# A change to a kernel

A Trainium2 kernel in raw Bass for eight cores. Each change is traced through the code before it is run; then its result is given, and at the end why.

## The inputs

From the reference program:

~~~python
D_MODEL = 2048
BATCH = 4
SEQ = 2048
DEPTH = 1
DEC_BATCH = 128
DEC_SEQ = 1
PAST_LEN = 16384
GLA_HEADS = 4
GLA_DK = 128
GLA_DV = 256
GLA_QK = GLA_HEADS * GLA_DK
GLA_V = GLA_HEADS * GLA_DV
GLA_GATE_RANK = 16
GLA_GATE_NORM = 16.0
RET_HEADS = 4
RET_DK = 256
RET_DV = 256
RET_QK = RET_HEADS * RET_DK
RET_V = RET_HEADS * RET_DV
ROPE_BASE = 10000.0
CHUNK = 64
EPS = 1e-6
D_FF = -(-8 * D_MODEL // (3 * 256)) * 256
SPLITS = (GLA_QK, GLA_QK, GLA_V, GLA_GATE_RANK, GLA_V, RET_QK, RET_QK, RET_V, RET_V, 2 * D_MODEL)
IN_WIDTH = sum(SPLITS)
def setup_inputs(seed: int = 0) -> dict:
    key = jax.random.key(seed)
    ks = jax.random.split(key, 20)
    nrm = lambda k, shape, s: jax.random.normal(k, shape, jnp.float32) * s
    gain = lambda k, shape: 1.0 + 0.01 * jax.random.normal(k, shape, jnp.float32)
    return {
        "x_prompt": nrm(ks[0], (BATCH, SEQ, D_MODEL), 1.0),
        "x_sample": nrm(ks[1], (DEC_BATCH, DEC_SEQ, D_MODEL), 1.0),
        "state_gla": nrm(ks[2], (DEPTH, DEC_BATCH, GLA_HEADS, GLA_DK, GLA_DV), 0.5),
        "state_ret": nrm(ks[3], (DEPTH, DEC_BATCH, RET_HEADS, RET_DK, RET_DV), 0.5),
        "norm_mix": gain(ks[4], (DEPTH, D_MODEL)),
        "w_in": nrm(ks[5], (DEPTH, D_MODEL, IN_WIDTH), D_MODEL ** -0.5),
        "w_gla_gate_up": nrm(ks[6], (DEPTH, GLA_GATE_RANK, GLA_QK), GLA_GATE_RANK ** -0.5),
        "b_gla_gate": nrm(ks[7], (DEPTH, GLA_QK), 0.1),
        "gla_norm_w": gain(ks[8], (DEPTH, GLA_DV)),
        "w_gla_up": nrm(ks[9], (DEPTH, GLA_V, D_MODEL), GLA_V ** -0.5),
        "ret_norm_w": gain(ks[10], (DEPTH, RET_DV)),
        "w_ret_up": nrm(ks[11], (DEPTH, RET_V, D_MODEL), RET_V ** -0.5),
        "w_out": nrm(ks[12], (DEPTH, D_MODEL, D_MODEL), D_MODEL ** -0.5),
        "norm_ffn": gain(ks[13], (DEPTH, D_MODEL)),
        "w_ffn_gate": nrm(ks[14], (DEPTH, D_MODEL, D_FF), D_MODEL ** -0.5),
        "w_ffn_up": nrm(ks[15], (DEPTH, D_MODEL, D_FF), D_MODEL ** -0.5),
        "w_ffn_down": nrm(ks[16], (DEPTH, D_FF, D_MODEL), D_FF ** -0.5),
        "norm_final": gain(ks[17], (D_MODEL,)),
    }
~~~

## The kernel

This version passes the check below. Parts that the changes do not touch are left out, as marked.

~~~python
import contextlib
import math
import numpy as np
import concourse.bass as bass
import concourse.mybir as mybir
from concourse.bass_utils import run_bass_kernel_spmd
F32 = mybir.dt.float32
BF16 = mybir.dt.bfloat16
AF = mybir.ActivationFunctionType
ALU = mybir.AluOpType
D = 2048
KT = 16
NS = 16
T_OWN = 1040
T_PRE = 1024
DFF = 5632
QA, KA, VA, GD, GA, QB, KB, VB, GB, MG = 0, 512, 1024, 2048, 2064, 3088, 4112, 5136, 6160, 7184
# ... lines 18 to 29 stand in the diff
        self.eng = eng
        self.seen = {}
    def wait_ge(self, sem, value):
        if value > self.seen.get(sem.name, 0):
            self.seen[sem.name] = value
            self.eng.wait_ge(sem, value)
class Count:
    def __init__(self, sem):
        self.sem = sem
        self.n = 0
    def mark(self, ins):
        ins.then_inc(self.sem, 1)
        self.n += 1
        return self.n
class GroupTable:
    def __init__(self):
        self.no, self.bank, self.use = {}, {}, {}
        self.used = [0] * 8
        self.rot = 0
    def add(self, key, banks):
        b = banks[self.rot % len(banks)]
        self.rot += 1
        self.no[key], self.bank[key], self.use[key] = len(self.no), b, self.used[b]
        self.used[b] += 1
class SlabTable:
    def __init__(self):
        self.slot, self.due, self.before, self.last = {}, {}, {}, {}
        self.order = []
        self.count = [0] * 4
        self.holder = [None] * 4
    def add(self, key, pieces):
# ... lines 61 to 65 left out
def unit_order(k):
# ... lines 67 to 83 left out
    done = 0
    for i, item in enumerate(dense):
# ... lines 86 to 88 left out
        done = upto
    if k % 8 == 7:
        out += steps_of(k)
    return out
def steps_of(k):
    p = UNITS[k][0]
    att = [("att", k, c, s) for c in range(8) for s in ((0, 1, 2) if p else (1, 2))]
    smp = [("smp", k, j) for j in range(NS + 4)] if p else []
    out = []
# ... lines 98 to 103 stand in the diff
    three, eight = (0, 1, 2), tuple(range(8))
    def slab(key, pieces):
        st.add(key, pieces)
        return key
    def group(key, banks, *slabs):
        gt.add(key, banks)
        for s in slabs:
            st.last[s] = gt.no[key]
# ... lines 112 to 146 left out
    for nt in range(16):
        slab(("MA", nt), 2)
        slab(("MU", nt), 2)
        for b in range(3):
            for q in ("ga", "gb"):
                group(("M", nt, b, q), eight, ("MA", nt))
            for q in ("ua", "ub"):
# ... lines 154 to 169 stand in the diff
            slab(("FU", f, j), 1)
            for q in range(2 if j < 5 else 1):
                for b in range(3):
                    group(("FG", f, j, q, b), eight, ("FG", f, j))
# ... lines 174 to 190 stand in the diff
    def din(n, s):
# ... lines 192 to 205 stand in the diff
    A = es.enter_context(nc.sbuf_tensor("arena", [128, NA], F32))
    AB = A.bitcast(BF16)
    ps = [es.enter_context(nc.psum_tensor("ps%d" % i, [128, 512], F32)) for i in range(8)]
    def Fv(off, n):
        return A[:, off // 4: off // 4 + n]
    def Hv(off, n):
        return AB[:, off // 2: off // 2 + n]
# ... lines 213 to 215 left out
    O_SML = 39424
    O_ONES = 40448
    O_GDT = 40960
    O_HT = 43072
    R0 = 76352
    W = R0 + 12288
# ... lines 222 to 230 left out
    O_OSTS = W + 73728
    O_ATM = [W + 73984 + i * 256 for i in range(2)]
    O_KTK = [W + 74496 + i * 512 for i in range(2)]
    O_U = [W + 75520 + i * 2048 for i in range(2)]
    O_ON = [W + 79616, W + 80128, W + 88320]
    O_OSB = [W + 80640, W + 81664, W + 88832]
    O_JNK2 = W + 82688
# ... lines 238 to 247 stand in the diff
    CMASK = CST[:, C_CM:C_CM + 128]
    IDB = Hv(O_IDB, 128)
    WGU = Hv(O_WGU, 512)
    SML = Fv(O_SML, 256)
    NEGB = SML[:, 0:4]; EPSC = SML[:, 4:5]; LNQ = SML[:, 5:6]
    SC = [SML[:, 16 + i * 8: 24 + i * 8] for i in range(10)]
    ELAST = [SML[:, 96 + 8 * i: 104 + 8 * i] for i in range(3)]
    EGS = [SML[:, 128 + 16 * i: 144 + 16 * i] for i in range(3)]
    ONES = Fv(O_ONES, 128)
    GDT = Hv(O_GDT, T_OWN)
    HT = Hv(O_HT, 16 * T_OWN).rearrange("p (k t) -> p k t", k=16)
    OT = Hv(O_OT, 16 * T_OWN).rearrange("p (k t) -> p k t", k=16)
    MT = Hv(O_MT, 16 * T_OWN).rearrange("p (k t) -> p k t", k=16)
# ... lines 261 to 267 stand in the diff
    S2 = [Fv(o, 9 * 256).rearrange("p (c e) -> p c e", c=9) for o in O_S2]
    SCR = [Fv(o, T_OWN) for o in O_SCR]
    SBF = Hv(O_SBF, 512)
    S0 = [Fv(o, 256) for o in O_S0]
    SN = [Fv(o, 256) for o in O_SN]
    SNB = [Hv(o, 256) for o in O_SNB]
    VM = [Hv(o, 256) for o in O_VM]
    KST = Hv(O_KST, 256)
    OSTS = Fv(O_OSTS, 32)
    ATM = [Hv(o, 128) for o in O_ATM]
    KTK = [Hv(o, 256) for o in O_KTK]
    U = [Fv(o, 512) for o in O_U]
    ON = [Hv(o, 256) for o in O_ON]
# ... lines 281 to 291 stand in the diff
    n_rot, n_e, n_o = len(rot_no), len(e_no), len(o_no)
    S = {}
    def sem(name):
# ... lines 295 to 303 stand in the diff
    state_out = sem("state_out"); y_out = sem("y_out")
    gemm_done = sem("gemm_done")
    emptied = [sem("emptied%d" % i) for i in range(8)]
    consts_ready = sem("consts_ready")
    x_rstd = sem("x_rstd"); xn_ready = sem("xn_ready")
    scores_done = sem("scores_done"); mask_done = sem("mask_done"); o_done = sem("o_done")
    ktr_done = sem("ktr_done"); ktk_ready = sem("ktk_ready"); kv_done = sem("kv_done")
    u_ready = sem("u_ready"); state_ready = sem("state_ready"); sbf_ready = sem("sbf_ready")
    osb_ready = sem("osb_ready"); mean_ready = sem("mean_ready"); ssq_ready = sem("ssq_ready")
    rstd_ready = sem("rstd_ready"); on_ready = sem("on_ready"); ont_done = sem("ont_done"); ot_ready = sem("ot_ready")
    rot_ready = sem("rot_ready"); cs_used = sem("cs_used")
    cumsum_ready = sem("cumsum_ready"); e_log = sem("e_log"); e_ready = sem("e_ready")
# ... lines 316 to 322 stand in the diff
    def own_no(k, c):
        return 8 * (k - 8) + c
    def smp_no(k, t, dt):
        p, br, h = UNITS[k]
        q = k - 8
        return (16 * 2 * q if q <= 4 else 128 + 16 * (q - 4)) + (2 * t + dt if br else t)
    def sbf_no(k, c):
# ... lines 330 to 345 left out
    def _(pe):
        w = Waits(pe)
        def begin(key):
            w.wait_ge(emptied[gt.bank[key]], gt.use[key])
            return ps[gt.bank[key]]
# ... lines 351 to 353 left out
        def emptied_of(key):
            w.wait_ge(emptied[gt.bank[key]], gt.use[key] + 1)
        def transposes(p, t, i):
            t0, t1 = TILES[min(p, 1)][t]
            n = t1 - t0
            xn = (XN if p < 2 else XN2)[i % 2]
            w.wait_ge(xn_ready, i + 1)
            for g in range(4):
                o = begin(("N", p, t, g))
                for j in range(4):
                    kt = g * 4 + j
                    ins = pe.matmul(o[:, j * 128: j * 128 + n], lhsT=xn[0:n, kt * 128:(kt + 1) * 128], rhs=IDB[0:n, 0:n], start=True, stop=True)
                ins.then_inc(gemm_done, 1)
        def att(k, c, s):
# ... lines 368 to 380 left out
            if s == 0:
                w.wait_ge(mask_done, a)
                w.wait_ge(ktk_ready, n)
                for dt in range(nd):
                    ins = pe.matmul(ps[3][:, 0:128], lhsT=KTt[hb][:, dt, c0:c1], rhs=QT[hb][:, dt, c0:c1], start=dt == 0, stop=dt == nd - 1)
                ins.then_inc(scores_done, 1)
            elif s == 1:
                if p:
# ... lines 389 to 393 left out
                    for dt in range(nd):
                        ins = pe.matmul(ps[4][:, 0:256], lhsT=QT[hb][:, dt, c0:c1], rhs=SBF[:, dt * 256:(dt + 1) * 256], start=False, stop=dt == nd - 1)
# ... lines 396 to 398 left out
                for dt in range(nd):
                    ins = pe.matmul(ps[3][:, 128 + dt * 128: 256 + dt * 128], lhsT=KTt[hb][:, dt, c0:c1], rhs=IDB, start=True, stop=True)
# ... lines 401 to 434 left out
        def smp(k, j):
# ... lines 436 to 439 left out
            if j == 0:
                w.wait_ge(sn_ready, smp_no(k, 0, 0))
                for dt in range(nd):
                    ins = pe.matmul(ps[7][0:16, dt * 128:(dt + 1) * 128], lhsT=KTt[hb][:, dt, 1024:1040], rhs=IDB, start=True, stop=True)
                ins.then_inc(kst_done, 1)
            elif j <= NS:
# ... lines 446 to 451 left out
                for dt in range(nd):
                    ins = pe.matmul(ps[7][:, dt * 256:(dt + 1) * 256], lhsT=KST[0:16, dt * 128:(dt + 1) * 128], rhs=VM[t % 2][0:16, :], start=True, stop=True)
# ... lines 454 to 456 left out
            elif j == NS + 2:
                w.wait_ge(osts_ready, q + 1)
                b4_free(o_no[(k, "s")], w)
                for ec in range(2):
                    ins = pe.matmul(ps[4][0:16, ec * 128:(ec + 1) * 128], lhsT=OSTS[:, ec * 16:(ec + 1) * 16], rhs=IDF, start=True, stop=True)
# ... lines 462 to 464 left out
        def fm(key, wv, c0, m, t0, t1):
            o = begin(key)[0:m, 0:t1 - t0]
            for kt in range(KT):
                ins = pe.matmul(o, lhsT=wv[:, kt, c0:c0 + m], rhs=HT[:, kt, t0:t1], start=kt == 0, stop=kt == KT - 1)
# ... lines 469 to 471 left out
        for p in (0, 1):
# ... lines 473 to 481 left out
            for k in range(8 * p, 8 * p + 8):
                br, h = UNITS[k][1:]
                for it in unit_order(k):
                    if it[0] == "rot":
                        t0, t1 = BLOCKS[p][it[2]]
                        wv = slab((it[1], k), 4096).rearrange("p (k n) -> p k n", k=KT)
                        for dt in (0, 1):
                            fm(("rot", k, it[1], it[2], dt), wv, dt * 128, 128, t0, t1)
                    elif it[0] == "gla":
                        t0, t1 = BLOCKS[p][it[2]]
                        wv = slab(("QK", k), 4096).rearrange("p (k n) -> p k n", k=KT)
                        fm(("gla", k, it[1], it[2]), wv, 0 if it[1] == "Q" else 128, 128, t0, t1)
                    elif it[0] == "E":
                        w.wait_ge(wgu_in, 16)
                        for b, (t0, t1) in enumerate(BLOCKS[p]):
                            emptied_of(("GD", p, b))
                            o = begin(("E", p, it[1], b))[:, 0:t1 - t0]
                            pe.matmul(o, lhsT=WGU[0:16, it[1] * 128:(it[1] + 1) * 128], rhs=GDT[0:16, t0:t1], start=True, stop=True).then_inc(gemm_done, 1)
                    elif it[0] in ("V", "S"):
                        t0, t1 = TILES[p][it[1]]
                        wv = slab((it[0], k), 4096).rearrange("p (k n) -> p k n", k=KT)
                        o = begin((it[0], k, it[1]))[0:t1 - t0, 0:256]
                        for kt in range(KT):
                            ins = pe.matmul(o, lhsT=HT[:, kt, t0:t1], rhs=wv[:, kt, :], start=kt == 0, stop=kt == KT - 1)
                        ins.then_inc(gemm_done, 1)
                    elif it[0] == "att":
                        att(it[1], it[2], it[3])
                    else:
                        smp(it[1], it[2])
        w.wait_ge(ot_ready, n_o)
        w.wait_ge(osb_ready, len(ret_no)); w.wait_ge(on_ready, n_o); w.wait_ge(u_ready, 128); w.wait_ge(sn_ready, smp_no(15, 15, 0) + 1); w.wait_ge(ktk_ready, 128); w.wait_ge(mask_done, 64)
# ... lines 513 to 519 stand in the diff
                    o = begin(("M", nt, b, q))[:, 0:t1 - t0]
# ... lines 521 to 567 stand in the diff
        own = Count(act_own)
        def gemm(key):
            w.wait_ge(gemm_done, gt.no[key] + 1)
            return ps[gt.bank[key]]
        def norm(i, xin, n, xn):
            sc = SC[i % 4]
            v = own.mark(act.activation(out=xn[0:n, :], in_=xin[0:n, :], func=AF.Square, accum_out=sc[0:n, 2:3]))
            w.wait_ge(act_own, v)
# ... lines 576 to 587 stand in the diff
            w.wait_ge(o_done, o + 1)
            o_ps = ps[4][0:n, 0:256]
            w.wait_ge(ssq_ready, o)
            if br == 0:
                act.activation(out=JNK2[0:n, :], in_=o_ps, func=AF.Square, accum_out=sc[0:n, 2:3]).then_inc(ssq_ready, 1)
            else:
                w.wait_ge(on_ready, o - 2)
                act.activation(out=OSB[o % 3][0:n, :], in_=o_ps, func=AF.Identity, accum_out=sc[0:n, 2:3]).then_inc(osb_ready, 1)
                w.wait_ge(mean_ready, ret_no[o] + 1)
                act.activation(out=JNK2[0:n, :], in_=OSB[o % 3][0:n, :], func=AF.Square, bias=sc[0:n, 3:4], accum_out=sc[0:n, 2:3]).then_inc(ssq_ready, 1)
            w.wait_ge(ssq_ready, o + 1)
            v = own.mark(act.activation(out=sc[0:n, 0:1], in_=sc[0:n, 2:3], func=AF.Ln, scale=1.0 / 256, bias=EPSC[0:n, :]))
            w.wait_ge(act_own, v)
            act.activation(out=sc[0:n, 1:2], in_=sc[0:n, 0:1], func=AF.Exp, scale=-0.5).then_inc(rstd_ready, 1)
# ... lines 602 to 627 left out
        def smp(k, j):
# ... lines 629 to 634 left out
            elif j <= NS:
                t = j - 1
                for dt in range(nd):
# ... lines 638 to 642 left out
                    dst = rs[t, h, dt * 128:(dt + 1) * 128, :] if br else gs[t, h]
# ... lines 644 to 653 left out
        for p in (0, 1):
# ... lines 655 to 667 left out
            for k in range(8 * p, 8 * p + 8):
                br, h = UNITS[k][1:]
                for it in unit_order(k):
# ... lines 671 to 694 left out
                    elif it[0] == "V":
                        t0, t1 = TILES[p][it[1]]
                        key = ("V", k, it[1])
                        act.activation(out=VS[k % 2][0:t1 - t0, it[1], :], in_=gemm(key)[0:t1 - t0, 0:256], func=AF.Copy).then_inc(emptied[gt.bank[key]], 1)
                    elif it[0] == "S":
# ... lines 700 to 704 left out
                        if i2 >= 2:
                            pk = ("S", 8 + (i2 - 2) // 9, (i2 - 2) % 9)
                            w.wait_ge(emptied[gt.bank[pk]], gt.use[pk] + 1)
                        v = own.mark(act.activation(out=th, in_=o, func=AF.Exp, scale=-1.0))
                        w.wait_ge(act_own, v)
                        v = own.mark(act.activation(out=th, in_=th, func=AF.Ln, bias=1.0))
                        w.wait_ge(act_own, v)
                        act.activation(out=th, in_=th, func=AF.Exp, scale=-1.0).then_inc(silu_sig, 1)
                    elif it[0] == "att":
                        att(it[1], it[2], it[3])
                    elif it[0] == "smp":
# ... lines 716 to 773 stand in the diff
        own = Count(dve_own)
        def gemm(key):
            w.wait_ge(gemm_done, gt.no[key] + 1)
            return ps[gt.bank[key]]
        def scale_rows(out, in0, scalar):
            return dve.tensor_scalar(out=out, in0=in0, scalar1=scalar, scalar2=0.0, op0=ALU.mult, op1=ALU.add)
        def norm(i, p, t, xin, xn, nwc):
            t0, t1 = TILES[min(p, 1)][t]
            n = t1 - t0
            w.wait_ge(x_rstd, i + 1)
            scale_rows(xn[0:n, :], xin[0:n, :], SC[i % 4][0:n, 1:2]).then_inc(xn_ready, 1)
            for g in range(4):
                key = ("N", p, t, g)
                o = gemm(key)
                dve.tensor_tensor(out=HT[:, g * 4:(g + 1) * 4, t0:t1], in0=o[:, :].rearrange("p (a b) -> p a b", a=4)[:, :, 0:n],
                                  in1=CST[:, nwc + g * 4: nwc + (g + 1) * 4].unsqueeze(2).broadcast_to([128, 4, n]), op=ALU.mult).then_inc(emptied[gt.bank[key]], 1)
        def rot(k, q, b):
# ... lines 791 to 794 left out
            col = C_DQ if q == "Q" else C_DK
            dst = (QT if q == "Q" else KTt)[k % 2]
# ... lines 797 to 839 left out
        def post(o, k, n, t0, t1):
            p, br, h = UNITS[k]
            nwc = C_RENW if br else C_GANW
# ... lines 843 to 908 left out
        for p in (0, 1):
# ... lines 910 to 912 left out
            for k in range(8 * p, 8 * p + 8):
                br, h = UNITS[k][1:]
                for it in unit_order(k):
                    if it[0] == "rot":
                        rot(k, it[1], it[2])
                    elif it[0] == "gla":
# ... lines 919 to 922 left out
                        dst, tab = (QT, SCR[2]) if it[1] == "Q" else (KTt, SCR[3])
                        dve.tensor_tensor(out=dst[k % 2][:, 0, t0:t1], in0=gemm(key)[:, 0:t1 - t0], in1=tab[:, t0:t1], op=ALU.mult).then_inc(emptied[gt.bank[key]], 1)
                    elif it[0] == "E":
# ... lines 926 to 930 left out
                        for c in range(8):
                            ins = dve.tensor_tensor_scan(out=SCR[1][:, c * 128:(c + 1) * 128], data0=ONES[:, 0:128], data1=SCR[0][:, c * 128:(c + 1) * 128],
                                                         initial=0.0, op0=ALU.mult, op1=ALU.add)
                        ins.then_inc(cumsum_ready, 1)
                    elif it[0] == "S":
                        n = TILES[p][it[1]][1] - TILES[p][it[1]][0]
                        key = ("S", k, it[1])
                        i2 = 9 * (k - 8) + it[1]
                        w.wait_ge(silu_sig, i2 + 1)
                        dve.tensor_tensor(out=S2[k % 2][0:n, it[1], :], in0=gemm(key)[0:n, 0:256], in1=TH[i2 % 2][0:n, :], op=ALU.mult).then_inc(emptied[gt.bank[key]], 1)
                    elif it[0] == "att":
                        att(it[1], it[2], it[3])
                    elif it[0] == "smp":
# ... lines 944 to 1013 stand in the diff
        pool.dma_start(out=WGU[0:16, :], in_=w_gup).then_inc(wgu_in, 16)
        def cols(src, c0, n, kt):
            return src[:, c0:c0 + n].rearrange("(k p) n -> p k n", p=128)
        for key in st.order:
            s = st.slot[key]
            if st.before[key] is not None:
                w.wait_ge(gemm_done, st.last[st.before[key]] + 1)
            name = key[0]
            if name in ("GD", "Q", "K", "V", "S"):
# ... lines 1023 to 1027 left out
                pool.dma_start(out=v, in_=cols(w_in, base, n, KT)).then_inc(ring_in[s], 16)
            elif name == "QK":
                h = UNITS[key[1]][2]
                v = RING[s].rearrange("p (k n) -> p k n", k=KT)
                pool.dma_start(out=v[:, :, 0:128], in_=cols(w_in, QA + h * 128, 128, KT)).then_inc(ring_in[s], 16)
                pool.dma_start(out=v[:, :, 128:256], in_=cols(w_in, KA + h * 128, 128, KT)).then_inc(ring_in[s], 16)
# ... lines 1034 to 1052 left out
    def _(sp):
        w = Waits(sp)
        sp.dma_start(out=CST, in_=cst).then_inc(const_in, 16)
        i = 0
        for p in (0, 1):
            src = xo if p else xp
# ... lines 1059 to 1062 left out
            for k in range(8 * p, 8 * p + 8):
                for it in unit_order(k):
                    if it[0] == "rot":
# ... lines 1066 to 1068 left out
                        if p and r == rot_no[(8, "Q", 0)]:
                            w.wait_ge(emptied[gt.bank[("gla", 7, "K", 1)]], gt.use[("gla", 7, "K", 1)] + 1)
# ... lines 1071 to 1073 left out
                    elif it[0] == "smp" and 1 <= it[2] <= NS:
                        br, h = UNITS[it[1]][1:]
                        t = it[2] - 1
                        for dt in range(2 if br else 1):
# ... lines 1078 to 1080 left out
                            sp.dma_start(out=S0[j % 4], in_=src_).then_inc(s0_in[j % 4], 16)
                    elif it[0] == "att" and p and it[2] == 7 and it[3] == 2:
                        br, h = UNITS[it[1]][1:]
                        w.wait_ge(state_ready, chunk_no(it[1], 7) + 1)
                        if br == 0:
                            sp.dma_start(out=gp[h], in_=state(br, h)).then_inc(state_out, 16)
                        else:
                            sp.dma_start(out=rp[h].rearrange("(d p) e -> p d e", p=128), in_=state(br, h).rearrange("p (d e) -> p d e", d=2)).then_inc(state_out, 16)
        n_smp = smp_no(15, 15, 0) + 1
# ... lines 1090 to 1105 stand in the diff
def _consts():
    ident = np.eye(128, dtype=np.float32)
    jj = np.arange(128)
    cmask = (jj[:, None] <= jj[None, :]).astype(np.float32)
    dq = np.zeros((128, 4, 128), np.float32)
    dk = np.zeros((128, 4, 128), np.float32)
    for h in range(4):
        dq[:, h, :] = np.exp((jj + 1) * _LG[h])[None, :]
        dk[:, h, :] = (np.exp(-(jj + 1) * _LG[h]) / 16.0)[None, :]
    return ident, cmask, dq.reshape(128, 512), dk.reshape(128, 512)
def _rope(pos):
    half = 128
    inv = (np.float32(10000.0) ** (-(np.arange(half, dtype=np.float32) / np.float32(half)))).astype(np.float32)
    ang = pos.astype(np.float32)[None, :] * inv[:, None]
    return np.stack([np.cos(ang), np.sin(ang)], axis=1).astype(np.float32)
def kernel(x_prompt, x_sample, state_gla, state_ret, norm_mix, w_in, w_gla_gate_up, b_gla_gate,
# ... lines 1122 to 1129 left out
    col = lambda v: np.ascontiguousarray(f(v).reshape(-1, 128).T)
    cst = np.zeros((128, NCST), np.float32)
    cst[:, C_ID:C_ID + 128] = ident
    cst[:, C_CM:C_CM + 128] = cmask
    cst[:, C_DQ:C_DQ + 512] = dq
    cst[:, C_DK:C_DK + 512] = dk
    cst[:, C_NMIX:C_NMIX + 16] = col(norm_mix[0])
    cst[:, C_NFFN:C_NFFN + 16] = col(norm_ffn[0])
# ... lines 1138 to 1148 stand in the diff
    for c in range(8):
        b, half = c // 2, c % 2
        xo = np.concatenate([x_prompt[b, half * 1024:(half + 1) * 1024], x_sample[c * NS:(c + 1) * NS, 0]], axis=0)
# ... lines 1152 to 1158 stand in the diff
        in_maps.append(m)
    res = run_bass_kernel_spmd(nc, in_maps, core_ids=list(range(8)))
    R = res.results
    y_prompt = np.zeros((4, 2048, D), np.float32)
    y_sample = np.zeros((128, 1, D), np.float32)
    gla_p = np.zeros((1, 4, 4, 128, 256), np.float32)
    ret_p = np.zeros((1, 4, 4, 256, 256), np.float32)
    gla_s = np.zeros((1, 128, 4, 128, 256), np.float32)
# ... lines 1167 to 1174 stand in the diff
        gla_s[0, c * NS:(c + 1) * NS] = R[c]["gs"]
        ret_s[0, c * NS:(c + 1) * NS] = R[c]["rs"]
    return (y_prompt, y_sample, gla_p, ret_p, gla_s, ret_s)
~~~

## The check

Each version is built for the chip and then run in the instruction-level simulator with its race detector on. The run must end, and the outputs must be finite and agree with the reference within bounds. A version can fail by a data race, a semaphore race, a deadlock, NaN or inf, wrong values, a read of memory that it has not written, or a refusal by the build. The simulator fills memory that was never written with NaN and refuses most reads of bytes that still belong to an earlier tile.

## Change 1, to the kernel above

~~~diff
--- before.py
+++ after.py
@@ -18,12 +18,13 @@
 IN_W = 11280
 EPS = 1e-6
 NCST = 1344
-C_ID, C_CM, C_DQ, C_DK, C_NMIX, C_NFFN, C_BG, C_GANW, C_RENW = 0, 128, 256, 768, 1280, 1296, 1312, 1316, 1318
+C_ID, C_CM, C_DQ, C_DK, C_NMIX, C_NFFN, C_BG, C_GANW, C_RENW, C_NFIN = 0, 128, 256, 768, 1280, 1296, 1312, 1316, 1318, 1320
 _LG = np.log1p(-np.exp(np.linspace(math.log(1.0 / 32), math.log(1.0 / 512), 4))).astype(np.float32).astype(np.float64)
 GAMMA = [float(np.exp(_LG[h])) for h in range(4)]
 G128 = [float(np.exp(128.0 * _LG[h])) for h in range(4)]
 BLOCKS = ([(0, 512), (512, 1024)], [(0, 512), (512, 1024), (1024, 1040)])
 TILES = ([(i * 128, (i + 1) * 128) for i in range(8)], [(i * 128, (i + 1) * 128) for i in range(8)] + [(1024, 1040)])
+FB = [(0, 348), (348, 694), (694, 1040)]
 UNITS = [(p, br, h) for p in (0, 1) for br in (1, 0) for h in range(4)]
 class Waits:
     def __init__(self, eng):
@@ -98,6 +99,8 @@
     for i in range(max(len(att), len(smp))):
         out += att[i:i + 1] + smp[i:i + 1]
     return out
+def column_order():
+    return [(nt, b) for nt in range(12) for b in range(3)] + [(nt, b) for b in range(3) for nt in range(12, 16)]
 def tables():
     gt, st = GroupTable(), SlabTable()
     rot_no, e_no, o_no, s_no = {}, {}, {}, {}
@@ -154,16 +157,11 @@
                 group(("M", nt, b, q), eight, ("MU", nt))
     for cg in range(8):
         slab(("O", cg), 1)
-    for cg in range(4):
-        for t in range(9):
-            group(("O", cg, t), eight, ("O", cg))
-    for t in range(10):
-        if t < 9:
-            for cg in range(4, 8):
-                group(("O", cg, t), eight, ("O", cg))
-        if t >= 1:
-            for g in range(4):
-                group(("N", 2, t - 1, g), eight)
+    for nt, b in column_order():
+        group(("O", nt, b), eight, ("O", nt // 2))
+        if nt == 13 and b:
+            group(("R2", b - 1), eight)
+    group(("R2", 2), eight)
     for f in range(4):
         for j in range(6):
             slab(("FG", f, j), 1)
@@ -174,17 +172,11 @@
                     group(("FU", f, j, q, b), eight, ("FU", f, j))
         for cg in range(8):
             slab(("FD", f, cg), 1)
-        if f < 3:
-            for cg in range(8):
-                for t in range(9):
-                    group(("FD", f, cg, t), eight, ("FD", f, cg))
-        else:
-            for cg in range(4):
-                for t in range(9):
-                    group(("FD", f, cg, t), eight, ("FD", f, cg))
-            for t in range(9):
-                for cg in range(4, 8):
-                    group(("FD", f, cg, t), eight, ("FD", f, cg))
+        for nt, b in (column_order() if f == 3 else [(nt, b) for nt in range(16) for b in range(3)]):
+            group(("FD", f, nt, b), eight, ("FD", f, nt // 2))
+            if f == 3 and nt == 13 and b:
+                group(("RF", b - 1), eight)
+    group(("RF", 2), eight)
     return gt, st, rot_no, e_no, o_no
 def build_program():
     nc = bass.Bass("TRN2", target_bir_lowering=False)
@@ -192,14 +184,14 @@
         return nc.dram_tensor(n, s, F32, kind="ExternalInput").ap()
     def dout(n, s):
         return nc.dram_tensor(n, s, F32, kind="ExternalOutput").ap()
-    xo = din("xo", [T_OWN, D]); xp = din("xp", [T_PRE, D])
+    xo = din("xo", [T_OWN, D]); xoT = din("xoT", [D, T_OWN]); xp = din("xp", [T_PRE, D])
     sg = din("sg", [NS, 4, 128, 256]); sr = din("sr", [NS, 4, 256, 256])
     w_in = din("w_in", [D, IN_W]); w_gup = din("w_gup", [16, 512])
     w_aup = din("w_aup", [1024, D]); w_bup = din("w_bup", [1024, D]); w_out = din("w_out", [D, D])
     w_fg = din("w_fg", [D, DFF]); w_fu = din("w_fu", [D, DFF]); w_fd = din("w_fd", [DFF, D])
-    cst = din("cst", [128, NCST]); nfb = din("nfb", [128, D])
+    cst = din("cst", [128, NCST])
     cso = din("cso", [128, 2, T_OWN]); csp = din("csp", [128, 2, T_PRE])
-    yo = dout("yo", [T_OWN, D]); gp = dout("gp", [4, 128, 256]); rp = dout("rp", [4, 256, 256])
+    yoT = dout("yoT", [D, T_OWN]); gp = dout("gp", [4, 128, 256]); rp = dout("rp", [4, 256, 256])
     gs = dout("gs", [NS, 4, 128, 256]); rs = dout("rs", [NS, 4, 256, 256])
     es = contextlib.ExitStack()
     NA = 53008
@@ -238,10 +230,10 @@
     O_TH = [W + 83712 + i * 1024 for i in range(2)]
     O_OT = W + 89856
     O_MT = W
-    O_MG = W + 33280
+    O_MG = R0
     O_X1 = W + 33280
-    O_LATE = W + 107008
-    assert O_OT + 33280 <= NA * 4 and O_LATE + 12288 <= NA * 4
+    O_LATE = O_X1 + 66560
+    assert O_OT + 33280 <= NA * 4 and O_LATE + 18432 <= NA * 4
     RING = [Hv(i * 8192, 4096) for i in range(4)]
     CST = Fv(O_CST, NCST)
     IDF = CST[:, C_ID:C_ID + 128]
@@ -261,7 +253,6 @@
     SST = Fv(R0, 12 * 256)
     XT = [Fv(O_OT + 8192 * i, D) for i in range(3)]
     XN = [Hv(O_OT + 24576 + 4096 * i, D) for i in range(2)]
-    XN2 = [Hv(O_LATE + 8192 + 4096 * i, D) for i in range(2)]
     QT = [Hv(o, 2 * T_OWN).rearrange("p (d t) -> p d t", d=2) for o in O_QT]
     KTt = [Hv(o, 2 * T_OWN).rearrange("p (d t) -> p d t", d=2) for o in O_KT]
     VS = [Hv(o, 9 * 256).rearrange("p (c e) -> p c e", c=9) for o in O_VS]
@@ -281,11 +272,12 @@
     OSB = [Fv(o, 256) for o in O_OSB]
     JNK2 = Hv(O_JNK2, 256)
     TH = [Fv(o, 256) for o in O_TH]
-    MGT = [Fv(O_MG + i * 2048, 512) for i in range(5)]
-    X1 = [Fv(O_X1 + i * 8192, D) for i in range(9)]
-    FT = [Fv(O_LATE + i * 2048, 512) for i in range(4)]
-    NFB = Fv(O_LATE, D)
-    JN = Hv(O_LATE + 8192, D)
+    MGT = [Fv(O_MG + i * 1408, 348) for i in range(8)]
+    X1T = Fv(O_X1, 16 * T_OWN).rearrange("p (k t) -> p k t", k=16)
+    FT = [Fv(O_LATE + i * 1408, 348) for i in range(2)]
+    SQ = [Fv(O_LATE + 2816 + i * 1408, 348) for i in range(2)]
+    ACC = [Fv(O_LATE + 5632 + i * 1408, 348) for i in range(3)]
+    RST = [Fv(O_LATE + 9856 + i * 1408, 348) for i in range(3)]
     def state(br, h):
         return SST[:, h * 256:(h + 1) * 256] if br == 0 else SST[:, 1024 + h * 512: 1536 + h * 512]
     gt, st, rot_no, e_no, o_no = tables()
@@ -295,9 +287,9 @@
         S[name] = es.enter_context(nc.semaphore(name))
         return S[name]
     ring_in = [sem("ring_in%d" % i) for i in range(4)]
-    const_in = sem("const_in"); wgu_in = sem("wgu_in"); nfb_in = sem("nfb_in")
+    const_in = sem("const_in"); wgu_in = sem("wgu_in")
     x_in = [sem("x_in%d" % i) for i in range(3)]
-    x1_in = [sem("x1_in%d" % i) for i in range(9)]
+    x1_in = [sem("x1_in%d" % i) for i in range(4)]
     cs_in = sem("cs_in")
     s0_in = [sem("s0_in%d" % i) for i in range(4)]
     sn_out = [sem("sn_out%d" % i) for i in range(4)]
@@ -316,7 +308,8 @@
     silu_sig = sem("silu_sig")
     kst_done = sem("kst_done"); kst_ready = sem("kst_ready"); vm_ready = sem("vm_ready"); outer_done = sem("outer_done")
     sn_ready = sem("sn_ready"); snb_ready = sem("snb_ready"); os_done = sem("os_done"); osts_ready = sem("osts_ready")
-    sig_ready = sem("sig_ready"); mt_ready = sem("mt_ready"); y_ready = sem("y_ready")
+    mt_ready = sem("mt_ready"); y_ready = sem("y_ready")
+    sq_ready = sem("sq_ready"); acc_ready = sem("acc_ready"); col_rstd = sem("col_rstd"); h2_ready = sem("h2_ready")
     act_own = sem("act_own"); dve_own = sem("dve_own")
     def chunk_no(k, c):
         return 8 * k + c
@@ -513,7 +506,7 @@
         for nt in range(16):
             ma = slab(("MA", nt), 4096).rearrange("p (k n) -> p k n", k=KT)
             mu = slab(("MU", nt), 2048).rearrange("p (k n) -> p k n", k=8)
-            for b, (t0, t1) in enumerate(BLOCKS[1]):
+            for b, (t0, t1) in enumerate(FB):
                 fm(("M", nt, b, "ga"), ma, 0, 128, t0, t1)
                 fm(("M", nt, b, "gb"), ma, 128, 128, t0, t1)
                 for q, c0, r0 in (("ua", 0, 0), ("ub", 128, 8)):
@@ -521,47 +514,42 @@
                     for kt in range(8):
                         ins = pe.matmul(o, lhsT=mu[:, kt, c0:c0 + 128], rhs=OT[:, r0 + kt, t0:t1], start=kt == 0, stop=kt == 7)
                     ins.then_inc(gemm_done, 1)
-        def down(key, slab_key, nk, src, t):
-            t0, t1 = TILES[1][t]
+        def columns(key, slab_key, nk, nt, b):
+            t0, t1 = FB[b]
             wv = slab(slab_key, nk * 256).rearrange("p (k n) -> p k n", k=nk)
-            o = begin(key)[0:t1 - t0, 0:256]
+            o = begin(key)[:, 0:t1 - t0]
             for kt in range(nk):
-                ins = pe.matmul(o, lhsT=src[:, kt, t0:t1], rhs=wv[:, kt, :], start=kt == 0, stop=kt == nk - 1)
+                ins = pe.matmul(o, lhsT=wv[:, kt, (nt % 2) * 128:(nt % 2) * 128 + 128], rhs=MT[:, kt, t0:t1], start=kt == 0, stop=kt == nk - 1)
             ins.then_inc(gemm_done, 1)
+        def column_sums(key, b, n_acc):
+            w.wait_ge(acc_ready, n_acc)
+            n = FB[b][1] - FB[b][0]
+            pe.matmul(begin(key)[:, 0:n], lhsT=ONES, rhs=ACC[b][:, 0:n], start=True, stop=True).then_inc(gemm_done, 1)
         w.wait_ge(mt_ready, 48)
-        for cg in range(4):
-            for t in range(9):
-                down(("O", cg, t), ("O", cg), KT, MT, t)
-        for t in range(10):
-            if t < 9:
-                for cg in range(4, 8):
-                    down(("O", cg, t), ("O", cg), KT, MT, t)
-            if t >= 1:
-                transposes(2, t - 1, 17 + t - 1)
-        for t in range(9):
-            for g in range(4):
-                emptied_of(("N", 2, t, g))
+        acc_at = {}
+        for x, (nt, b) in enumerate(column_order()):
+            acc_at[b] = x + 1
+        for nt, b in column_order():
+            columns(("O", nt, b), ("O", nt // 2), KT, nt, b)
+            if nt == 13 and b:
+                column_sums(("R2", b - 1), b - 1, acc_at[b - 1])
+        column_sums(("R2", 2), 2, acc_at[2])
         for f in range(4):
             for j in range(6):
                 ncols = 256 if j < 5 else 128
                 wg = slab(("FG", f, j), KT * ncols).rearrange("p (k n) -> p k n", k=KT)
                 wu = slab(("FU", f, j), KT * ncols).rearrange("p (k n) -> p k n", k=KT)
                 for q in range(ncols // 128):
-                    for b, (t0, t1) in enumerate(BLOCKS[1]):
+                    for b, (t0, t1) in enumerate(FB):
+                        w.wait_ge(h2_ready, 16 * (b + 1))
                         fm(("FG", f, j, q, b), wg, q * 128, 128, t0, t1)
                         fm(("FU", f, j, q, b), wu, q * 128, 128, t0, t1)
             emptied_of(("FU", f, 5, 0, 2))
-            if f < 3:
-                for cg in range(8):
-                    for t in range(9):
-                        down(("FD", f, cg, t), ("FD", f, cg), 11, MT, t)
-            else:
-                for cg in range(4):
-                    for t in range(9):
-                        down(("FD", f, cg, t), ("FD", f, cg), 11, MT, t)
-                for t in range(9):
-                    for cg in range(4, 8):
-                        down(("FD", f, cg, t), ("FD", f, cg), 11, MT, t)
+            for nt, b in (column_order() if f == 3 else [(nt, b) for nt in range(16) for b in range(3)]):
+                columns(("FD", f, nt, b), ("FD", f, nt // 2), 11, nt, b)
+                if f == 3 and nt == 13 and b:
+                    column_sums(("RF", b - 1), b - 1, 48 + acc_at[b - 1])
+        column_sums(("RF", 2), 2, 48 + acc_at[2])
     @block.scalar
     def _(act):
         w = Waits(act)
@@ -576,12 +564,6 @@
             v = own.mark(act.activation(out=sc[0:n, 0:1], in_=sc[0:n, 2:3], func=AF.Ln, scale=1.0 / D, bias=EPSC[0:n, :]))
             w.wait_ge(act_own, v)
             act.activation(out=sc[0:n, 1:2], in_=sc[0:n, 0:1], func=AF.Exp, scale=-0.5).then_inc(x_rstd, 1)
-        def sigmoid(dst, src, bank, done):
-            act.activation(out=dst, in_=src, func=AF.Exp, scale=-1.0).then_inc(emptied[bank], 1)
-            w.wait_ge(emptied[bank], done)
-            v = own.mark(act.activation(out=dst, in_=dst, func=AF.Ln, bias=1.0))
-            w.wait_ge(act_own, v)
-            return act.activation(out=dst, in_=dst, func=AF.Exp, scale=-1.0)
         def head_norm(o, k, n):
             br = UNITS[k][1]
             sc = SC[4 + o % 6]
@@ -716,58 +698,53 @@
                         smp(it[1], it[2])
         z = 0
         for nt in range(16):
-            for b, (t0, t1) in enumerate(BLOCKS[1]):
+            for b, (t0, t1) in enumerate(FB):
                 n = t1 - t0
                 for x, q, u in ((0, "ga", "ua"), (1, "gb", "ub")):
                     key = ("M", nt, b, q)
                     o = gemm(key)[:, 0:n]
-                    if z:
-                        pk = ("M", nt, b - 1, u) if b else ("M", nt - 1, 2, u)
+                    if z >= 2:
+                        pk = ("M", (z - 2) // 3, (z - 2) % 3, u)
                         w.wait_ge(emptied[gt.bank[pk]], gt.use[pk] + 1)
-                    sigmoid(MGT[x][:, 0:n], o, gt.bank[key], gt.use[key] + 1).then_inc(sig_ready, 1)
+                    act.activation(out=MGT[4 * (z % 2) + x][:, 0:n], in_=o, func=AF.Sigmoid).then_inc(emptied[gt.bank[key]], 1)
                 z += 1
-        for t in range(9):
-            n = TILES[1][t][1] - TILES[1][t][0]
-            key = ("O", 7, t)
+        sq = [0]
+        def squares(key, nt, b):
+            t0, t1 = FB[b]
             w.wait_ge(emptied[gt.bank[key]], gt.use[key] + 1)
-            if t >= 2:
-                w.wait_ge(gemm_done, gt.no[("N", 2, t - 2, 3)] + 1)
-            if i >= 4:
-                w.wait_ge(xn_ready, i - 3)
-            norm(i, X1[t], n, XN2[i % 2])
-            i += 1
-        r = 0
+            out = ACC[b] if nt == 0 else SQ[sq[0] % 2]
+            w.wait_ge(acc_ready, sq[0] - 1)
+            act.activation(out=out[:, 0:t1 - t0], in_=X1T[:, nt, t0:t1], func=AF.Square).then_inc(sq_ready, 1)
+            sq[0] += 1
+        def rstd(key, b):
+            n = FB[b][1] - FB[b][0]
+            o = gemm(key)[:, 0:n]
+            act.activation(out=RST[b][:, 0:n], in_=o, func=AF.Ln, scale=1.0 / D, bias=EPSC).then_inc(emptied[gt.bank[key]], 1)
+            w.wait_ge(emptied[gt.bank[key]], gt.use[key] + 1)
+            act.activation(out=RST[b][:, 0:n], in_=RST[b][:, 0:n], func=AF.Exp, scale=-0.5).then_inc(col_rstd, 1)
+        for nt, b in column_order():
+            squares(("O", nt, b), nt, b)
+            if nt == 13 and b:
+                rstd(("R2", b - 1), b - 1)
+        rstd(("R2", 2), 2)
         past = []
         for f in range(4):
             for j in range(6):
                 for q in range(2 if j < 5 else 1):
-                    for b, (t0, t1) in enumerate(BLOCKS[1]):
-                        key = ("FG", f, j, q, b)
+                    for b, (t0, t1) in enumerate(FB):
+                        key, ku = ("FG", f, j, q, b), ("FU", f, j, q, b)
                         o = gemm(key)[:, 0:t1 - t0]
-                        if r == 0:
-                            w.wait_ge(emptied[gt.bank[("N", 2, 8, 3)]], gt.use[("N", 2, 8, 3)] + 1)
+                        r = len(past)
                         if r >= 2:
                             w.wait_ge(emptied[gt.bank[past[r - 2]]], gt.use[past[r - 2]] + 1)
-                        past.append(key)
-                        ft = FT[r % 2][:, 0:t1 - t0]
-                        v = own.mark(act.activation(out=ft, in_=o, func=AF.Exp, scale=-1.0))
-                        w.wait_ge(act_own, v)
-                        v = own.mark(act.activation(out=ft, in_=ft, func=AF.Ln, bias=1.0))
-                        w.wait_ge(act_own, v)
-                        act.activation(out=ft, in_=ft, func=AF.Exp, scale=-1.0).then_inc(sig_ready, 1)
-                        r += 1
-        for t in range(9):
-            n = TILES[1][t][1] - TILES[1][t][0]
-            key = ("FD", 3, 7, t)
-            w.wait_ge(emptied[gt.bank[key]], gt.use[key] + 1)
-            if t:
-                w.wait_ge(x_rstd, i)
-            else:
-                w.wait_ge(nfb_in, 16)
-            if i >= 4:
-                w.wait_ge(y_ready, t - 3)
-            norm(i, X1[t], n, JN)
-            i += 1
+                        past.append(ku)
+                        act.activation(out=FT[r % 2][:, 0:t1 - t0], in_=o, func=AF.Silu).then_inc(emptied[gt.bank[key]], 1)
+        for nt, b in column_order():
+            squares(("FD", 3, nt, b), nt, b)
+            if nt == 13 and b:
+                w.wait_ge(h2_ready, 48)
+                rstd(("RF", b - 1), b - 1)
+        rstd(("RF", 2), 2)
     @block.vector
     def _(dve):
         w = Waits(dve)
@@ -944,70 +921,74 @@
                         smp(it[1], it[2])
         z = 0
         for nt in range(16):
-            for b, (t0, t1) in enumerate(BLOCKS[1]):
+            for b, (t0, t1) in enumerate(FB):
                 n = t1 - t0
-                for x, u in ((0, "ua"), (1, "ub")):
-                    key = ("M", nt, b, u)
-                    w.wait_ge(sig_ready, 2 * z + x + 1)
-                    w.wait_ge(mt_ready, z)
-                    dve.tensor_tensor(out=MGT[2 + x][:, 0:n], in0=gemm(key)[:, 0:n], in1=MGT[x][:, 0:n], op=ALU.mult).then_inc(emptied[gt.bank[key]], 1)
+                m = MGT[4 * (z % 2): 4 * (z % 2) + 4]
+                for x, q, u in ((0, "ga", "ua"), (1, "gb", "ub")):
+                    key, kg = ("M", nt, b, u), ("M", nt, b, q)
+                    w.wait_ge(emptied[gt.bank[kg]], gt.use[kg] + 1)
+                    w.wait_ge(mt_ready, z - 1)
+                    dve.tensor_tensor(out=m[2 + x][:, 0:n], in0=gemm(key)[:, 0:n], in1=m[x][:, 0:n], op=ALU.mult).then_inc(emptied[gt.bank[key]], 1)
                     w.wait_ge(emptied[gt.bank[key]], gt.use[key] + 1)
-                dve.tensor_tensor(out=MT[:, nt, t0:t1], in0=MGT[2][:, 0:n], in1=MGT[3][:, 0:n], op=ALU.add).then_inc(mt_ready, 1)
+                dve.tensor_tensor(out=MT[:, nt, t0:t1], in0=m[2][:, 0:n], in1=m[3][:, 0:n], op=ALU.add).then_inc(mt_ready, 1)
                 z += 1
-        def down(key, cg, t):
-            n = TILES[1][t][1] - TILES[1][t][0]
-            xs = X1[t][0:n, cg * 256:(cg + 1) * 256]
-            dve.tensor_tensor(out=xs, in0=xs, in1=gemm(key)[0:n, 0:256], op=ALU.add).then_inc(emptied[gt.bank[key]], 1)
-        for cg in range(4):
-            for t in range(9):
-                w.wait_ge(x1_in[t], 16)
-                down(("O", cg, t), cg, t)
-        for t in range(10):
-            if t < 9:
-                for cg in range(4, 8):
-                    down(("O", cg, t), cg, t)
-            if t >= 1:
-                norm(i, 2, t - 1, X1[t - 1], XN2[i % 2], C_NFFN)
-                i += 1
+        def add_columns(key, nt, b):
+            t0, t1 = FB[b]
+            xs = X1T[:, nt, t0:t1]
+            dve.tensor_tensor(out=xs, in0=xs, in1=gemm(key)[:, 0:t1 - t0], op=ALU.add).then_inc(emptied[gt.bank[key]], 1)
+        sq = [0]
+        def add_squares(nt, b):
+            n = FB[b][1] - FB[b][0]
+            w.wait_ge(sq_ready, sq[0] + 1)
+            w.wait_ge(acc_ready, sq[0])
+            if nt == 0:
+                dve.tensor_copy(out=SML[:, 180:181], in_=EPSC).then_inc(acc_ready, 1)
+            else:
+                dve.tensor_tensor(out=ACC[b][:, 0:n], in0=ACC[b][:, 0:n], in1=SQ[sq[0] % 2][:, 0:n], op=ALU.add).then_inc(acc_ready, 1)
+            sq[0] += 1
+        def norm_columns(b, nwc, out, count, done):
+            t0, t1 = FB[b]
+            w.wait_ge(col_rstd, count)
+            for kt in range(16):
+                dve.scalar_tensor_tensor(out=out[:, kt, t0:t1], in0=X1T[:, kt, t0:t1], scalar=CST[:, nwc + kt:nwc + kt + 1], in1=RST[b][:, 0:t1 - t0],
+                                         op0=ALU.mult, op1=ALU.mult).then_inc(done, 1)
+        order = column_order()
+        for x, (nt, b) in enumerate(order):
+            if b == 0 or x >= 36:
+                w.wait_ge(x1_in[nt // 4], 16)
+            add_columns(("O", nt, b), nt, b)
+            if x:
+                add_squares(*order[x - 1])
+            if nt == 14 and b:
+                norm_columns(b - 1, C_NFFN, HT, b, h2_ready)
+        add_squares(*order[47])
+        norm_columns(2, C_NFFN, HT, 3, h2_ready)
         r = 0
-        last = None
         for f in range(4):
             for j in range(6):
                 for q in range(2 if j < 5 else 1):
-                    for b, (t0, t1) in enumerate(BLOCKS[1]):
+                    for b, (t0, t1) in enumerate(FB):
                         n = t1 - t0
                         kg, ku = ("FG", f, j, q, b), ("FU", f, j, q, b)
-                        w.wait_ge(sig_ready, 96 + r + 1)
-                        if last is not None:
-                            w.wait_ge(emptied[gt.bank[last]], gt.use[last] + 1)
-                        dve.tensor_tensor(out=FT[2 + r % 2][:, 0:n], in0=gemm(kg)[:, 0:n], in1=FT[r % 2][:, 0:n], op=ALU.mult).then_inc(emptied[gt.bank[kg]], 1)
                         w.wait_ge(emptied[gt.bank[kg]], gt.use[kg] + 1)
-                        dve.tensor_tensor(out=MT[:, j * 2 + q, t0:t1], in0=FT[2 + r % 2][:, 0:n], in1=gemm(ku)[:, 0:n], op=ALU.mult).then_inc(emptied[gt.bank[ku]], 1)
-                        last = ku
+                        dve.tensor_tensor(out=MT[:, j * 2 + q, t0:t1], in0=FT[r % 2][:, 0:n], in1=gemm(ku)[:, 0:n], op=ALU.mult).then_inc(emptied[gt.bank[ku]], 1)
                         r += 1
             if f < 3:
-                for cg in range(8):
-                    for t in range(9):
-                        key = ("FD", f - 1, cg, t) if f else ("O", cg, t)
+                for nt in range(16):
+                    for b in range(3):
+                        key = ("FD", f - 1, nt, b) if f else ("O", nt, b)
                         w.wait_ge(emptied[gt.bank[key]], gt.use[key] + 1)
-                        down(("FD", f, cg, t), cg, t)
-        for cg in range(4):
-            for t in range(9):
-                key = ("FD", 2, cg, t)
-                w.wait_ge(emptied[gt.bank[key]], gt.use[key] + 1)
-                down(("FD", 3, cg, t), cg, t)
-        w.wait_ge(nfb_in, 16)
-        for t in range(10):
-            if t < 9:
-                for cg in range(4, 8):
-                    key = ("FD", 2, cg, t)
-                    w.wait_ge(emptied[gt.bank[key]], gt.use[key] + 1)
-                    down(("FD", 3, cg, t), cg, t)
-            if t >= 1:
-                n = TILES[1][t - 1][1] - TILES[1][t - 1][0]
-                w.wait_ge(x_rstd, i + 1)
-                dve.scalar_tensor_tensor(out=X1[t - 1][0:n, :], in0=X1[t - 1][0:n, :], scalar=SC[i % 4][0:n, 1:2], in1=NFB[0:n, :], op0=ALU.mult, op1=ALU.mult).then_inc(y_ready, 1)
-                i += 1
+                        add_columns(("FD", f, nt, b), nt, b)
+        for x, (nt, b) in enumerate(order):
+            key = ("FD", 2, nt, b)
+            w.wait_ge(emptied[gt.bank[key]], gt.use[key] + 1)
+            add_columns(("FD", 3, nt, b), nt, b)
+            if x:
+                add_squares(*order[x - 1])
+            if nt == 14 and b:
+                norm_columns(b - 1, C_NFIN, X1T, 3 + b, y_ready)
+        add_squares(*order[47])
+        norm_columns(2, C_NFIN, X1T, 6, y_ready)
     @block.gpsimd
     def _(pool):
         w = Waits(pool)
@@ -1090,16 +1071,19 @@
         for j in range(4):
             w.wait_ge(sn_out[j], 16 * (n_smp // 4))
         w.wait_ge(state_out, 16 * 8)
-        w.wait_ge(mt_ready, 48)
-        for t, (t0, t1) in enumerate(TILES[1]):
-            sp.dma_start(out=X1[t][0:t1 - t0, :], in_=xo[t0:t1, :]).then_inc(x1_in[t], 16)
-        key = ("FU", 3, 5, 0, 2)
-        w.wait_ge(emptied[gt.bank[key]], gt.use[key] + 1)
-        sp.dma_start(out=NFB, in_=nfb).then_inc(nfb_in, 16)
-        for t, (t0, t1) in enumerate(TILES[1]):
-            w.wait_ge(y_ready, t + 1)
-            sp.dma_start(out=yo[t0:t1, :], in_=X1[t][0:t1 - t0, :]).then_inc(y_out, 16)
-        w.wait_ge(y_out, 16 * 9)
+        w.wait_ge(ot_ready, n_o)
+        w.wait_ge(sbf_ready, 72)
+        xv = xoT.rearrange("(k p) t -> p k t", p=128)
+        for g in range(4):
+            if g == 3:
+                w.wait_ge(gemm_done, gt.no[("M", 15, 2, "ub")] + 1)
+            sp.dma_start(out=X1T[:, 4 * g:4 * g + 4, :], in_=xv[:, 4 * g:4 * g + 4, :]).then_inc(x1_in[g], 16)
+        yv = yoT.rearrange("(k p) t -> p k t", p=128)
+        for b, (t0, t1) in enumerate(FB):
+            for g in range(4):
+                w.wait_ge(y_ready, 16 * b + 4 * g + 4)
+                sp.dma_start(out=yv[:, 4 * g:4 * g + 4, t0:t1], in_=X1T[:, 4 * g:4 * g + 4, t0:t1]).then_inc(y_out, 16)
+        w.wait_ge(y_out, 16 * 12)
     es.close()
     return nc
 _CACHE = {}
@@ -1138,11 +1122,11 @@
     cst[:, C_BG:C_BG + 4] = col(b_gla_gate[0])
     cst[:, C_GANW:C_GANW + 2] = col(gla_norm_w[0])
     cst[:, C_RENW:C_RENW + 2] = col(ret_norm_w[0])
-    nfb = np.ascontiguousarray(np.broadcast_to(f(norm_final)[None, :], (128, D)))
+    cst[:, C_NFIN:C_NFIN + 16] = col(norm_final)
     shared = {
         "w_in": f(w_in[0]), "w_gup": f(w_gla_gate_up[0]), "w_aup": f(w_gla_up[0]), "w_bup": f(w_ret_up[0]),
         "w_out": f(w_out[0]), "w_fg": f(w_ffn_gate[0]), "w_fu": f(w_ffn_up[0]), "w_fd": f(w_ffn_down[0]),
-        "cst": cst, "nfb": nfb,
+        "cst": cst,
     }
     in_maps = []
     zeros_pre = np.zeros((T_PRE, D), np.float32)
@@ -1152,7 +1136,7 @@
         xp = x_prompt[b, 0:1024] if half == 1 else zeros_pre
         pos_o = np.concatenate([np.arange(half * 1024, (half + 1) * 1024), np.full(NS, 16384)])
         m = dict(shared)
-        m.update({"xo": np.ascontiguousarray(xo), "xp": np.ascontiguousarray(xp),
+        m.update({"xo": np.ascontiguousarray(xo), "xoT": np.ascontiguousarray(xo.T), "xp": np.ascontiguousarray(xp),
                   "sg": np.ascontiguousarray(state_gla[0, c * NS:(c + 1) * NS]),
                   "sr": np.ascontiguousarray(state_ret[0, c * NS:(c + 1) * NS]),
                   "cso": _rope(pos_o), "csp": _rope(np.arange(0, 1024))})
@@ -1167,8 +1151,8 @@
     ret_s = np.zeros((1, 128, 4, 256, 256), np.float32)
     for c in range(8):
         b, half = c // 2, c % 2
-        y_prompt[b, half * 1024:(half + 1) * 1024] = R[c]["yo"][0:1024]
-        y_sample[c * NS:(c + 1) * NS, 0] = R[c]["yo"][1024:1040]
+        y_prompt[b, half * 1024:(half + 1) * 1024] = R[c]["yoT"].T[0:1024]
+        y_sample[c * NS:(c + 1) * NS, 0] = R[c]["yoT"].T[1024:1040]
         if half == 1:
             gla_p[0, b] = R[c]["gp"]
             ret_p[0, b] = R[c]["rp"]
~~~

### Trace

1. The diff, in order.
- Constants: `C_NFIN` at 1320, `FB` (widths 348, 346, 346), `column_order()` (48 pairs).
- `tables()`: groups O and FD become feature-major, with new groups R2 and RF.
- DRAM: `xoT` and `yoT` replace the token-major residual load and `yo`; `nfb` goes.
- Layout: `O_MG` moves from `W + 33280` to `R0`. `MGT` becomes eight 1408-byte tiles. `X1T`, `SQ`, `ACC` and `RST` are new, and `FT` shrinks to two tiles; `X1`, `XN2`, `NFB` and `JN` go.
- Semaphores: `x1_in` shrinks to 4; `sq_ready`, `acc_ready`, `col_rstd` and `h2_ready` are new; `sig_ready` and `nfb_in` go.
- PE: `columns` and `column_sums` replace `down` and the second transposes.
- ACT: direct Sigmoid and Silu, `squares`, `rstd`.
- DVE: double-buffered merge, `add_columns`, `add_squares`, `norm_columns`.
- SP: X1T loads move earlier, and the output stores are split 12 ways.
- Host: transposes and `C_NFIN` columns.

2. Layout. R0 = 76352 and W = 88640, so `O_X1` = 121920. X1T takes 16 * 4160 = 66560 bytes, to 188480, which is `O_LATE`. RST ends at 188480 + 9856 + 4224 = 202560, and the assert's 206912 is below NA*4 = 212032. OT spans 178496 to 211776. `C_NFIN` ends at 1336, inside `NCST` 1344. The sums fit; the overlaps need checking in time.

3. X1T against OT. Load group g spans 16640 bytes. Groups 0 to 2 end at 171840, below OT. Group 3 spans 171840 to 188480 and meets OT; its line is `w.wait_ge(gemm_done, gt.no[("M", 15, 2, "ub")] + 1)`, the last reader of OT. Groups 0 to 2 cover attention scratch at W+33280 to W+83200. SP has waited for `ot_ready`, `sbf_ready` 72, `sn_out` and `state_out`. JNK2 ends at W+83200, and its ACT writer precedes `ot_ready`. Some offsets there are in left-out lines, so full cover cannot be shown.

4. ACC and SQ against OT. ACT's first `squares` waits for `emptied` of ("O", 0, 0). DVE fills that after a PE matmul queued behind every M matmul. The Trainium skill's TensorE page says matmuls complete in program order, so OT's reads are finished.

5. Accumulation protocol. At x=0 ACT writes ACC[0] and raises `sq_ready` to 1; DVE's marker copy into SML column 180 (EGS ends at 176) raises `acc_ready` to 1. At x=5, SQ[1] is rewritten after `acc_ready` >= 4, which means item 3, its last reader, is done. At x=47 the wait is 46. The first read of ACC[b] by DVE follows `sq_ready` for a later item, after ACT wrote it. The slots agree.

6. Can `column_sums` deadlock? Entry (15, 0) is x=39, so PE needs `acc_ready` >= 40 after issuing x=41, entry (13, 1). DVE's trip x=40 runs `add_squares(order[39])`, needing only groups already issued. ACT's `rstd` follows squares 41, whose wait is 40. DVE's `norm_columns` stands at x=42, after x=41 is drained. The tail R2 2 needs 48, produced by `add_squares(*order[47])`. No cycle. The second pass uses 48 + acc_at with `sq` carried on, giving 88 to 96. Group numbers follow PE issue order in both passes.

7. Reuse in the FFN. RST is rewritten only after `h2_ready` 48. HT blocks are gated by `16 * (b + 1)`. FT[r % 2] waits for `past[r - 2]` emptied, DVE's reading multiply. MT rewriting for f=1 follows FU groups queued behind all FD readers. X1T in-place scaling follows `col_rstd`, which follows every square of that block; stores wait for 16b + 4g + 4, up to 48. Each closes.

8. The new place of MGT. `MGT = [Fv(O_MG + i * 1408, 348) for i in range(8)]` with `O_MG = R0` occupies R0 to R0+11264. The line `SST = Fv(R0, 12 * 256)` occupies R0 to R0+12288. So the merge tiles lie on the recurrent states. Inside the merge, z=0 uses tiles 0 to 3 and z=1 tiles 4 to 7; ACT waits for group z-2's multiply and DVE for `mt_ready` z-1, so double buffering is sound. The remaining question is the last reader of SST.

9. Readers of SST. On SP, `sp.dma_start(out=gp[h], in_=state(br, h)).then_inc(state_out, 16)` reads a head after `state_ready`. Unit 15 is (1, 0, 3): columns 768 to 1024, bytes R0+3072 to R0+4096. MGT[2] is R0+2816 to R0+4224, written by DVE at z=0. Unit 15's (7, 2) step comes last: `steps_of(15)` has 24 attention entries against 20 sample entries, so this transfer is the latest of the eight.

10. What orders that read before the write? DVE at z=0 waits for `emptied` of the gate group, `mt_ready`, and `gemm_done` through `gemm(key)`. ACT's Sigmoid into MGT[0] and MGT[1] waits only for `gemm_done`. PE before the merge waits for `ot_ready`, `osb_ready`, `on_ready`, `u_ready`, `sn_ready`, `ktk_ready` and `mask_done`, all compute signals. None carries the completion of a state store. `state_ready` orders the store's start after the update, not its end before the overwrite.

11. The printed wait on that completion is SP's `w.wait_ge(state_out, 16 * 8)`. SP's next signal to compute is `x1_in`, which DVE first waits for in the O phase, after all 48 merge columns. The same holds for MGT[0] over heads 0 and 1 (bytes 0 to 1408): old transfers, but still unordered. The skill's DMA page says only the full increment means data has landed, and that DMAs are asynchronous to the engines; DVE never consumes it. The gpsimd lines 1034 to 1052, which feed the merge slabs, are left out, but nothing printed suggests a `state_out` wait there.

12. Severity. The old `O_MG` at W+33280 kept the merge away from SST, so no such wait was needed; the move to R0 creates a write-after-read hazard on each core. Simulated values may survive if the store finishes during the first gate matmuls, but the detector judges ordering, and there is none.

13. Forecast: the accumulation counters and late-phase buffers close. The state stores against the first MGT writes are unordered on every schedule, and this is met before any output. A data race is expected first; the chance left over belongs to an unseen wait.

Verdict before the run: it fails with a data race (chance of passing: 9 in 100).

### Result

The version failed with a data race.

~~~text
RaceCondition: Single-core race (core 0)
WRITE(arena) without proper synchronization with prior op READ(arena) that updates state_out to 128, but this WRITE only waited on state_out >= 112. The prior op is SDMA packets on HWDGE queue of SP (qSPDynamicHW) engines 0,1,2,3,4,5,6,7,8,9,10,11,12,13,14,15 (#249 on engine 0).
Prior Instruction I-28223 :  SP DMACopy out=[dt.float32@gp_set+98304:[[256, 128], [1, 256]]] in=[dt.float32@arena_set+19856:[[53008, 128], [1, 256]]] queue=qSPDynamicHW mode=Copy oob_is_err=True cce_op=AluOpType.bypass single_packet=False ant_dge_precooked=True  update:S[state_out]+=16
Current Instruction I-25519 : DVE TensorTensor out=[dt.float32@arena_set+19792:[[53008, 128], [1, 348]]] in=[dt.float32@ps7_set:[[512, 128], [1, 348]], dt.float32@arena_set+19088:[[53008, 128], [1, 348]]] op=AluOpType.mult  update:S[emptied7]++1
~~~

## Trying a fix

Steps 9 to 11 found it. Arena column 19856 is R0+3072, unit 15's `gp` store, the eighth (128). Column 19792 is `MGT[2]`, written by DVE. The reported 112 covers seven stores, likely through a left-out line; only `MGT[2]` meets the eighth, so DVE needs 128.

~~~diff
--- before.py
+++ after.py
@@ -925,4 +925,5 @@
                 n = t1 - t0
                 m = MGT[4 * (z % 2): 4 * (z % 2) + 4]
+                w.wait_ge(state_out, 16 * 8)
                 for x, q, u in ((0, "ga", "ua"), (1, "gb", "ub")):
                     key, kg = ("M", nt, b, u), ("M", nt, b, q)
~~~

DVE's first merge multiply now follows all eight completed stores; `Waits` emits the wait once. SP issues the last store after attention, so no cycle arises. ACT's gate tiles miss bytes R0+3072 to R0+4096, and its earlier Sigmoid writes passed. The remaining risk is a fault this one hid: the early `X1T` loads over partly unprinted attention buffers, or the counters of the later norm passes. Chance of passing: 77 in 100.

The patched version passed the check.

The run confirms that waiting for all eight stores before DVE's first merge multiply removes the race; the patched version was not run on a chip. The patch cures the fault and keeps the whole change, giving up only the overlap of that multiply with a store still in flight. ACT's Sigmoid tiles cover bytes of earlier stores; their order rests on a path that the printed lines do not show, and the cause's "likely through a left-out line" is a guess.

## Why change 1 failed

The rule is that of the Trainium skill's DMA page: only the full increment of a DMA's semaphore shows that it is finished, so an engine that overwrites the source of a store needs that count itself or through a chain, unless the store's reads are ordered before the write in another way. One such way is a wait for the full count of a later transfer on the same rings: within one ring a later packet's write comes after an earlier packet's read. SP issues no transfer between unit 15's store and its own wait for all eight, so the last store has no such cover. SP's own wait for the full count leads to no signal that the merge waits for.

Before the change `O_MG` was `W + 33280`, away from `SST`, and the merge needed no such wait. A chip could send merge data out as a state in `gp`; the frequency is not run.

The trace in hindsight. The forecast was right. Step 9 decided it: unit 15's store is the latest of the eight and `MGT[2]` covers its bytes.

Some claims are too wide. Step 10, "None carries the completion of a state store": the message credits the write with seven of the eight stores, so only the last was unordered. Step 11, "old transfers, but still unordered", for heads 0 and 1: those two are among the seven. The printed lines do not show which path ordered them; the `S0` loads of unit 15, which SP issues behind the first seven stores, are a candidate, but the waits for `s0_in` are left out. Step 12's "the detector judges ordering, and there is none" and step 13's "The state stores against the first MGT writes are unordered on every schedule" are too wide in the same way.

Step 10 is also wrong to list `mt_ready` among DVE's waits at z=0: the value asked for is -1, and `Waits` issues a wait only for a value above what it has seen, so there is none.

The patched version passed, so the check finds no fault in step 3's open overlap of X1T with attention scratch, nor in the accumulation counters of steps 5 and 6. The message settles step 11's guess about the left-out gpsimd lines: no path, through them or elsewhere, gave the write the full count.

To carry over. To carry over, in full: when a scratch buffer is moved onto memory that SP still stores from by DMA, check that each engine that writes it is ordered after the reads of every store whose bytes it overwrites, by the full count of the store's semaphore or by that of a later transfer on the same rings, on its own engine or through a chain; a wait on the issuing queue alone does not order another engine's write.
